# A change to a kernel

A Trainium2 kernel in raw Bass. Each change is traced through the code before it is run; then its result is given, and at the end why.

## The inputs

From the reference program:

~~~python
D_MODEL = 1024
BATCH = 1
SEQ = 256
DEPTH = 2
CHUNK = 64
N_MIXERS = 2
N_ATTN_LAYERS = (DEPTH + 1) // 2
N_REC_LAYERS = DEPTH // 2
N_HEADS = 16
HEAD_DIM = D_MODEL // N_HEADS
LEFT_CHUNKS = 8
BAND_CHUNKS = LEFT_CHUNKS + 1
BAND = BAND_CHUNKS * CHUNK
MAX_REL_DIST = 128
N_REL = 2 * MAX_REL_DIST + 1
NEG_INF = -1e30
D_RNN = D_MODEL
N_RG_BLOCKS = 8
RG_BLOCK = D_RNN // N_RG_BLOCKS
CONV_WIDTH = 4
RG_C = 8.0
D_FF = 4 * D_MODEL
RMS_EPS = 1e-6
DEPTH_2 = 1
HEAD_DIM_2 = 64
ATTN_WIDTH = D_MODEL // 2
N_ATTN_HEADS = ATTN_WIDTH // HEAD_DIM_2
N_KV_HEADS = 2
KV_WIDTH = N_KV_HEADS * HEAD_DIM_2
WINDOW = 128
BLOCK = 128
ROPE_THETA = 500000.0
ROTARY_DIM = HEAD_DIM_2 // 4
POOL_WINDOWS = (2, 4, 8, 16)
N_POOL_GROUPS = len(POOL_WINDOWS)
POOL_WIDTH = D_MODEL // 2
POOL_GROUP_WIDTH = POOL_WIDTH // N_POOL_GROUPS
MIX_WIDTH = ATTN_WIDTH + POOL_WIDTH
IN_WIDTH = ATTN_WIDTH + 2 * KV_WIDTH + POOL_WIDTH
D_FF_2 = 2816
EPS = 1e-6
_drawn_inputs = setup_inputs
def setup_inputs(seed=0):
    out = dict(first_inputs(seed))
    for name, value in second_inputs(seed + 1).items():
        if name != "x":
            out[name + "_2"] = value
    return out
def setup_inputs(seed=0):
    import zlib
    import numpy as np
    out = dict(_drawn_inputs(seed))
    spreads = {}
    factors = {'rec_b_ga': 28.226,
     'rec_b_gx': 8.0,
     'rec_b_o': 4.418,
     'sink_logits_2': 30.501,
     'ffn2_norm_2': 3.067}
    for name, (base, spread) in spreads.items():
        noise = np.random.default_rng([zlib.crc32(name.encode()), seed]).standard_normal(out[name].shape)
        drawn = base * np.exp(spread * noise) if base else spread * noise
        out[name] = jnp.asarray(drawn.astype(out[name].dtype))
    for name, factor in factors.items():
        out[name] = (out[name] * factor).astype(out[name].dtype)
    return out
~~~

## The kernel

This version passes the check below. Parts that the changes do not touch are left out, as marked.

~~~python
from dataclasses import dataclass, field
import numpy as np
import concourse.bass as bass
from concourse import mybir
F32 = mybir.dt.float32
F32R = mybir.dt.float32r
BF16 = mybir.dt.bfloat16
ACT = mybir.ActivationFunctionType
ALU = mybir.AluOpType
P = 128
S = 256
T = S // P
D = 1024
KB = D // P
EPS = 1e-6
HD = 64
# ... lines 17 to 29 left out
RING = 4
RAW = 4
LOOK = RING - 1
HALVED = 3
WARM = 32
HALF = D // 2
# ... lines 36 to 42 left out
class Ffn:
# ... lines 44 to 54 left out
    def sums(self, p, i):
        return (self.g0 if self.nu == 1 else 2 * self.g0 - G_NU2) + self.nu * p + i + 1
    def banks(self, p, i):
        b = 4 + 2 * (p % 2 if self.nu == 1 else i)
        return b, b + 1
    def ups(self, p):
        return self.n0 if p == 0 else self.n0 + self.each * p - 1
# ... lines 62 to 74 left out
def pair(ap):
    return ap.rearrange("p (b s) -> p b s", b=2)
def r32(ap):
    return ap.bitcast(F32)
def build(nc, A, out):
    def sb(name, shape, dt=F32):
        return nc.alloc_sbuf_tensor(name, shape, dt)[tuple(slice(None) for _ in shape)]
    raw = [sb(f"raw{i}", [P, PIECE]) for i in range(RAW)]
    w_hi = [sb(f"w_hi{i}", [P, PIECE], F32R) for i in range(RING)]
    w_lo = [sb(f"w_lo{i}", [P, PIECE], F32R) for i in range(RING)]
    h = sb("h", [P, T, D])
    xT = sb("xT", [P, KB, 2, S], F32R)
    xT_hi, xT_lo = xT[:, :, 0, :], xT[:, :, 1, :]
    z_hi, z_lo = sb("z_hi", [P, 3, 2 * S], F32R), sb("z_lo", [P, 3, 2 * S], F32R)
    rms = sb("rms", [P, S])
    ident, ones = sb("ident", [P, P]), sb("ones", [P, S])
    zeros = sb("zeros", [P, P], BF16)
    diag = sb("diag", [P, T, P])
    rstd, rstd2, var = sb("rstd", [P, T]), sb("rstd2", [P, T]), sb("var", [P, T])
    root = sb("root", [P, T])
    down_scale = sb("down_scale", [P, T])
    minus_half = sb("minus_half", [P, T])
    ssq, ssq2 = sb("ssq", [P, 2 * T]), sb("ssq2", [P, T])
    ncols = sum(n for _, n in VECTORS)
    cols = sb("cols", [P, ncols])
    extra = sb("extra", [P, 4 * KB])
    gate_w = sb("gate_w", [P, 2, KB, P])
    pool_w = sb("pool_w", [P, PG, P])
    tiny = sb("tiny", [P, 6, 4])
    sink = sb("sink", [P, HEADS_2])
    vbuf = sb("v", [P, T, D])
    b_o = sb("b_o", [P, D], F32R)
    both = sb("both", [P, P], F32R)
    firsts = sb("firsts", [P, 2])
    work_bytes = 47 * 1024
    work = nc.alloc_sbuf_tensor("work", [P, work_bytes // 4], F32)
    bank = [nc.alloc_psum_tensor(f"bank{i}", [P, 512], F32)[:, :] for i in range(8)]
    acc = [[bank[0], bank[1]], [bank[2], bank[3]]]
    def at(kib, *shape):
        n, o = int(np.prod(shape)), int(kib * 256)
        assert (o + n) * 4 <= work_bytes, (kib, shape)
        v = work[:, o:o + n]
        if len(shape) == 1:
            return v
        names = "abcd"[:len(shape)]
        return v.rearrange(f"p ({' '.join(names)}) -> p {' '.join(names)}", **dict(zip(names, shape)))
    col_at, c = {}, 0
    for name, n in VECTORS:
        col_at[name], c = c, c + n
    def col(name, k):
        return cols[:, col_at[name] + k:col_at[name] + k + 1]
    def vec(name, i=0):
        return cols[:, col_at[name] + i * KB:col_at[name] + (i + 1) * KB]
    sem = nc.alloc_semaphore
    landed = [sem(f"landed{i}") for i in range(RAW)]
    hi_done, lo_done, used = sem("hi_done"), sem("lo_done"), sem("used")
    landed_first = [sem(f"landed_first{i}") for i in range(HALVED)]
    hi_first, lo_first = sem("hi_first"), sem("lo_first")
    x_in = [sem(f"x_in{i}") for i in range(3)]
    landed_left, hi_left, lo_left = sem("landed_left"), sem("hi_left"), sem("lo_left")
    vec_in = [sem(f"vec_in{g}") for g in range(2)]
    in_rel, in_bias, in_gate_a, in_gate_x, in_pool_w, in_sink, in_b_o, in_norm_final, in_norm_last, \
        in_rope, in_mask2, in_pool_m = (sem(f"in_{n}") for n in (
            "rel", "bias", "gate_a", "gate_x", "pool_w", "sink", "b_o", "norm_final", "norm_last", "rope",
            "mask2", "pool_m"))
    er_out, out_done = sem("er_out"), sem("out_done")
    consts = sem("consts")
    vec_turned, cols_done = sem("vec_turned"), sem("cols_done")
    acc_done, h_added, ss_done = sem("acc_done"), sem("h_added"), sem("ss_done")
    turned, xhi_done, xlo_done = sem("turned"), sem("xhi_done"), sem("xlo_done")
    x_first = sem("x_first")
    ss_both, var_done, rstd_done, diag_done, spread_done, rms_done = (sem(n) for n in (
        "ss_both", "var_done", "rstd_done", "diag_done", "spread_done", "rms_done"))
# ... lines 148 to 153 stand in the diff
        "sp_step", "sp_exp", "er_near", "er_far", "bias_done", "v_done", "qk_left"))
    mix_hi, mix_lo = sem("mix_hi"), sem("mix_lo")
    conv_pad, x_left, y_left, conv_first, conv_tap, gates_done, r_done, ig_done, nt_done, bx_done = (sem(n) for n in (
        "conv_pad", "x_left", "y_left", "conv_first", "conv_tap", "gates_done", "r_done", "ig_done", "nt_done",
        "bx_done"))
    a_done, sq_done, m_done, mult_done, b_done, hs_done, y_done, o_done = (sem(n) for n in (
        "a_done", "sq_done", "m_done", "mult_done", "b_done", "hs_done", "y_done", "o_done"))
    bo_hi, bo_rest, bo_done = sem("bo_hi"), sem("bo_rest"), sem("bo_done")
    mix_left, pc_closed, pc_left, pool_d, d_left, v_turned, v2_done = (sem(n) for n in (
        "mix_left", "pc_closed", "pc_left", "pool_d", "d_left", "v_turned", "v2_done"))
    cos_done, lanes_done, sin_done, rope_done, pool_y = (sem(n) for n in (
        "cos_done", "lanes_done", "sin_done", "rope_done", "pool_y"))
    last_h, last_ss, last_var, last_root, last_r, last_hn, last_left, last_right = (sem(n) for n in (
        "last_h", "last_ss", "last_var", "last_root", "last_r", "last_hn", "last_left", "last_right"))
    def u_src(w, c):
        return w.rearrange("(k p) c -> p k c", p=P)[:, :, c:c + 2 * P]
    def d_src(w, r):
        return w[r:r + 2 * P, :].rearrange("(k p) c -> p k c", p=P)
    def ffn_pieces(ups, down, pairs):
        order = [u_src(w, 0) for w in ups]
        for p in range(1, pairs):
            order += [u_src(w, p * 2 * P) for w in ups]
            order.append(d_src(down, (p - 1) * 2 * P))
        return order + [d_src(down, (pairs - 1) * 2 * P)]
    def pool_src(i):
        return A["w_in2"][i * 4 * P:(i + 1) * 4 * P, 768:1280].rearrange("(k p) c -> p k c", p=P)
    def q_src(i):
        both = A["w_in2"].rearrange("(k p) c -> p k c", p=P)
        return [both[:, :, (2 * n + i) * P:(2 * n + i + 1) * P] for n in range(KV_2)]
    def heads_src(i, n):
        o = (n * 4 + 2 * i) * HD
        return A["w_out"][o:o + P, :].rearrange("(b p) c -> p b c", p=HD)
    pieces = [d_src(A["w_qkv"][:, 2 * D:3 * D], i * 2 * P) for i in range(4)]
    pieces += [u_src(A["w_qkv"], m % 2 * D + m // 2 * 2 * P) for m in range(8)]
    pieces += [d_src(A["w_o"], i * 2 * P) for i in range(4)]
    pieces += ffn_pieces([A["w1"][0]], A["w2"][0], FM0.pairs)
    pieces += [u_src(A["w_in"], m * 2 * P) for m in range(8)]
    pieces += [d_src(A["rec_w_o"], i * 2 * P) for i in range(4)]
    pieces += ffn_pieces([A["w1"][1]], A["w2"][1], FM1.pairs)
    pieces += ffn_pieces([A["f1_gate"], A["f1_up"]], A["f1_down"], FF1.pairs)
    pieces += [u_src(A["w_in2"], 512), q_src(0), pool_src(0), pool_src(1), q_src(1)]
    pieces += [d_src(A["w_out"], (2 + i) * 2 * P) for i in range(2)]
    pieces += [[heads_src(i, n) for n in range(KV_2)] for i in range(2)]
    pieces += ffn_pieces([A["f2_gate"], A["f2_up"]], A["f2_down"], FF2.pairs)
    assert len(pieces) == TOTAL
    def by_channel(n, to, here, *more):
        if n in (N_MIX + 1, N_MIX + 4):
            here = here.rearrange("p (n k c) -> p k n c", n=2, c=HD)
            to, *more = (x.rearrange("p (k n c) -> p k n c", n=2, c=HD) for x in (to, *more))
        return to, here, *more
    BY_HEAD = (N_MIX + 1, N_MIX + 4, N_OUT + 2, N_OUT + 3)
    vec_rows = at(0, 2, P)
    VEC_ROWS = [P, ncols - P]
    junk, junk_first = at(0, 2 * T, HALF), at(24, 2 * T, HALF)
    turn_banks = [[bank[i] for i in {L0: (5, 6, 7, 4), X2: (6, 7, 4, 5)}.get(j, (6, 7, 0, 2))] for j in range(7)]
    MIX_BANK = {0: 0, 1: 2, 4: 0}
    spread_bank = {L0: bank[7], L1: bank[7], F1: bank[1], X2: bank[7], F2: bank[1]}
    a_ = vec("a_param")
    spp, spn, gg = extra[:, 0:KB], extra[:, KB:2 * KB], extra[:, 2 * KB:3 * KB]
    conv_bias = extra[:, 3 * KB:]
    gains = [vec("norm_mix0"), vec("norm_mlp0"), vec("norm_mix1"), vec("norm_mlp1"), gg, vec("mix_norm"),
             vec("ffn2_norm")]
    tmp, low = [at(0, 2 * S), at(2, 2 * S), at(4, 2 * S)], at(12, 2 * S)
    table, er = at(4, FAR + 1), at(5.5, ER)
    sp = [at(7 + i / 16, KB) for i in range(6)]
    qT, kT, bias = at(24, KB, S), at(32, KB, S), at(8, N_HEADS, S)
    er_dram = nc.dram_tensor("er_scratch", [N_HEADS, ER], F32, kind="Internal").ap()
    BP = S + CONV - 1
    xb, xc, rr, nt = at(4, KB, BP), at(13, KB, S), at(21, KB, S), at(29, KB, S)
    ig, sq = [at(37, 2, S), at(45, 2, S)], [at(39, 2, S), at(41, 2, S)]
    def blocks(x, p):
        return x[:, 2 * p:2 * p + 2, :]
    def rec_home(p):
# ... lines 227 to 235 left out
    pc_bank, d_bank, y_bank = [bank[1], bank[3]], [bank[1], bank[3]], [bank[2], bank[1]]
# ... lines 237 to 241 left out
    class Heads:
        def __init__(self, name, pairs, widths, q, k, v, masks, pt, homes, sinks):
# ... lines 244 to 247 left out
            self.qkhi, self.qklo, self.s, self.tm, self.nm, self.ex, self.rc, self.pn, self.tr, self.pt0, self.pt1, \
                self.pv, self.oo = (sem(f"{name}_{k}") for k in ("qkhi", "qklo", "s", "tm", "nm", "ex", "rc", "pn", "tr",
                                                                "pt0", "pt1", "pv", "o"))
            if sinks:
                self.sd, self.es, self.sa = (sem(f"{name}_{k}") for k in ("sd", "es", "sa"))
# ... lines 253 to 259 left out
        def turn_bank(self, j, hd):
            return bank[0 if not self.sinks and hd and j < 5 else 7]
# ... lines 262 to 281 left out
    def row_bcast(a, n, rows=P):
        return bass.AP(tensor=a.tensor, offset=a.offset, ap=[[0, rows], [1, n]])
    def sync(e):
        def x_part(i):
            here = slice([0, 2 * P, HALF][i], [2 * P, HALF, D][i])
            e.dma_start(h[:, :, here], A["x"].rearrange("(t p) c -> p t c", p=P)[:, :, here]).then_inc(x_in[i], 16)
        x_part(0)
        for n, src in enumerate(pieces):
            if n >= RAW:
                e.wait_ge(lo_done, n - RAW + 1)
            if n in BY_HEAD:
                for i, part in enumerate(src):
                    if n < N_OUT:
                        here = raw[n % RAW].rearrange("p (n k c) -> p n k c", n=2, k=KB)[:, i, :, :]
                    else:
                        here = raw[n % RAW][i * HD:(i + 1) * HD, :].rearrange("p (k c) -> p k c", k=2)
                    e.dma_start(here, part).then_inc(landed[n % RAW], 16)
                continue
            dst = raw[n % RAW].rearrange("p (k c) -> p k c", k=src.shape[1])
            if n == 0:
                e.dma_start(dst[:, 0, 0:HALF], src[:, 0, 0:HALF]).then_inc(landed_left, 16)
                e.dma_start(dst[:, 0, HALF:D], src[:, 0, HALF:D]).then_inc(landed_first[0], 16)
                e.dma_start(dst[:, 1, :], src[:, 1, :]).then_inc(landed[0], 16)
                x_part(1)
            elif n < HALVED:
                e.dma_start(dst[:, 0, :], src[:, 0, :]).then_inc(landed_first[n], 16)
                e.dma_start(dst[:, 1, :], src[:, 1, :]).then_inc(landed[n], 16)
                if n == 1:
                    x_part(2)
            else:
                e.dma_start(dst, src).then_inc(landed[n % RAW], 16)
        right = slice(HALF, D)
        for t in range(T):
            e.wait_ge(last_right, t + 1)
            e.dma_start(out[t * P:(t + 1) * P, right], res[:, t, right]).then_inc(out_done, 16)
        e.wait_ge(out_done, 64)
        e.wait_ge(er_out, 16)
        e.nop()
    def scalar(e):
        def hi(n):
            e.wait_ge(landed[n % RAW], 16 * (n // RAW + 1 + sum(m <= n and (n - m) % RAW == 0 for m in BY_HEAD)))
            if n >= RING:
                e.wait_ge(used, n - RING + 1)
            e.activation(*by_channel(n, w_hi[n % RING], raw[n % RAW]), ACT.Copy).then_inc(hi_done, 1)
        def hi_part(n, kk):
            here = slice(kk * D, (kk + 1) * D)
            e.wait_ge(landed[n] if kk else landed_first[n], 16)
            e.activation(w_hi[n][:, here], raw[n][:, here], ACT.Copy).then_inc(hi_done if kk else hi_first, 1)
        def hi_half(half):
            here = slice(half * HALF, (half + 1) * HALF)
            e.wait_ge(landed_first[0] if half else landed_left, 16)
            e.activation(w_hi[0][:, here], raw[0][:, here], ACT.Copy).then_inc(hi_first if half else hi_left, 1)
        def x_hi(j, k):
            e.wait_ge(turned, KB * j + k + 1)
            e.activation(xT_hi[:, k, :], turn_banks[j][k % 4][:, 0:S], ACT.Copy,
                         scale=gains[j][:, k:k + 1]).then_inc(xhi_done, 1)
        def square(j, half, t):
            if j:
                e.wait_ge(h_added, 4 * (j - 1) + 2 * half + t + 1)
            else:
                for part in ((2,) if half else (0, 1)):
                    e.wait_ge(x_in[part], 16)
            i = 2 * half + t
            e.activation((junk if j else junk_first)[:, i, :], h[:, t, half * HALF:(half + 1) * HALF], ACT.Square,
                         accum_out=ssq[:, i:i + 1]).then_inc(ss_done, 1)
        def turn(j, later):
            for t in range(T):
                square(j, 0, t)
            for k in range(4):
                x_hi(j, k)
            hi(later)
            for t in range(T):
                square(j, 1, t)
# ... lines 355 to 364 stand in the diff
                low_leaves(f, p, 0)
            e.wait_ge(z_g, f.g0 + p - G_NU2 + 1)
            e.activation(tmp[0], tmp[0], ACT.Silu).then_inc(z_s, 1)
        def z_finish(f, p):
            g, s = f.g0 + p, p % f.bufs
            if f.nu == 1 or p:
                low_leaves(f, p, f.nu - 1)
            e.wait_ge(z_f, g + 1)
            if p >= f.bufs:
                e.wait_ge(used, f.down(p - f.bufs) + 1)
            e.activation(z_hi[:, s, :], tmp[f.nu], ACT.Copy).then_inc(zhi_done, 1)
        def normed_squares():
            for t in range(T):
                e.wait_ge(hn_done, t + 1)
                e.activation(at(16 + 4 * t, D), h[:, t, :], ACT.Square, accum_out=ssq2[:, t:t + 1]).then_inc(hn_ss, 1)
        def feed_forward(f, beside=None):
            if f.nu == 2:
                low_leaves(f, 0, 0)
            if f.j != M1:
                hi(f.n0 + LOOK)
            if f.nu == 2:
                if f.j == F1:
                    normed_squares()
                low_leaves(f, 0, 1)
                hi(f.n0 + 1 + LOOK)
                gate(f, 0)
            z_finish(f, 0)
            if f.j == M1:
                hi(f.n0 + LOOK)
            for p in range(1, f.pairs):
                n = f.ups(p)
                if beside and p == 6:
                    beside()
                if n + LOOK < TOTAL:
                    hi(n + LOOK)
                if f.nu == 2:
                    gate(f, p)
                    if n + 1 + LOOK < TOTAL:
                        hi(n + 1 + LOOK)
                z_finish(f, p)
                if n + f.nu + LOOK < TOTAL:
                    hi(n + f.nu + LOOK)
        def split_qk(a, j):
            if j >= 2:
                e.wait_ge(a.s, 2 * j - 2)
            q_hi, k_hi = qk_home(a, j)[0]
            e.activation(q_hi, a.q[:, j, :], ACT.Copy).then_inc(a.qkhi, 1)
            if not a.sinks:
                e.activation(k_hi, a.key(j), ACT.Copy).then_inc(a.qkhi, 1)
        def exps(a, j, heads=(0, 1)):
            for hd in heads:
                e.wait_ge(a.sd, 4 * j + 2 * hd + 2)
                c = slice(2 * hd, 2 * hd + 2)
                e.activation(es[:, c], sd[:, c], ACT.Exp).then_inc(a.es, 1)
                e.wait_ge(a.nm, 2 * j + hd + 1)
                for t in range(T):
                    c = 2 * hd + t
                    p_ = a.pp(j, hd)[:, a.cut(t)]
                    ex = e.activation(p_, p_, ACT.Exp, bias=nm[:, c:c + 1], accum_out=sm[:, c:c + 1])
                ex.then_inc(a.ex, 1)
        def scale_weights(a, j, hd):
            e.wait_ge(a.rc, 2 * j + hd + 1)
            for t in range(T):
                c = 2 * hd + t
                p_ = a.pp(j, hd)[:, a.cut(t)]
                pn = e.activation(p_, p_, ACT.Copy, scale=rc[:, c:c + 1])
            pn.then_inc(a.pn, 1)
        def copy_turned(a, j):
            n = len(a.tiles) * P
            e.wait_ge(a.tr, 2 * j + 2)
            if j:
                e.wait_ge(a.pv, j)
# ... lines 437 to 446 left out
        def split_o(a, m):
            e.wait_ge(a.oo, 2 * m + 2)
            if m == 1:
                e.wait_ge(used, N_QK + 8)
# ... lines 451 to 475 left out
        for t in range(T):
            e.wait_ge(v_closed, t + 1)
            e.wait_ge(rstd_done, SPREAD[L0])
            for half in range(2):
                if t and half:
                    e.wait_ge(used, N_V + 4)
# ... lines 482 to 516 left out
        turn(M0, N_WO + 3 + LOOK)
        feed_forward(FM0, bias_hi)
        turn(L1, N_REC - 1 + LOOK)
        def gates(n):
            dst = bank[n % 4]
# ... lines 522 to 544 left out
        def mixed(p):
            e.wait_ge(o_done, p + 1)
            if p == 3:
                e.wait_ge(used, N_REC + 8)
# ... lines 549 to 582 left out
        turn(M1, FM1.n0 + 1)
        hi(FM1.n0 + 2)
        feed_forward(FM1)
        turn(F1, FF1.n0 - 1 + LOOK)
        feed_forward(FF1)
        turn(X2, N_MIX - 1 + LOOK)
        def pc_leave(t):
            if t == 0:
                e.wait_ge(pc_closed, 1)
            else:
                e.wait_ge(used, N_MIX + 4)
# ... lines 594 to 597 left out
        def pool_split(p, homes):
            e.wait_ge(pool_y, 2 * p + 2)
            if p:
                e.wait_ge(used, N_MIX + 5)
# ... lines 602 to 604 left out
        def o_leaves(j):
# ... lines 606 to 609 left out
            e.activation(xT_hi[:, 4 + j, :], bank[6][:, 0:S] if j else q2[:, 0, :], ACT.Copy).then_inc(mix_hi, 1)
# ... lines 611 to 613 left out
        for t in range(T):
            e.activation(v2[:, t, :], bank[7][:, t * P:(t + 1) * P], ACT.Copy).then_inc(v2_done, 1)
# ... lines 616 to 657 left out
        turn(F2, N_OUT + 3 + LOOK)
# ... lines 659 to 676 left out
    def vector(e):
# ... lines 678 to 691 left out
        def add(j, n_next, half, t):
            here = slice(half * HALF, (half + 1) * HALF)
            if (half, t) == (1, 1):
                e.wait_ge(used, n_next)
# ... lines 696 to 700 left out
        def x_lo(j, k):
# ... lines 702 to 705 left out
            e.scalar_tensor_tensor(out=xT_lo[:, k, :], in0=turn_banks[j][k % 4][:, 0:S], scalar=gains[j][:, k:k + 1],
                                   in1=r32(xT_hi[:, k, :]), op0=ALU.mult, op1=ALU.subtract).then_inc(xlo_done, 1)
# ... lines 708 to 719 left out
        def turn(j, n_next, ahead=LOOK - 1):
            if j in SCALED:
                e.wait_ge(scale_done, SCALED[j])
            for t in range(T):
                add(j, n_next, 0, t)
            for k in range(4):
                x_lo(j, k)
            for t in range(T):
                add(j, n_next, 1, t)
            for k in range(4, KB):
                x_lo(j, k)
            variance(j)
            if j == X2:
                lo(N_MIX + 1)
            lo(n_next + ahead)
            if j in SPREAD and j != F1:
                diags(j)
# ... lines 737 to 739 left out
        def sums(f, p, i, t):
            e.wait_ge(used, f.ups(p) + i + 1)
            for b, n in enumerate(f.banks(p, i)):
                e.wait_ge(z_low, 2 * f.sums(p, i) - 1 + b)
                here = slice(b * S, (b + 1) * S)
                e.tensor_tensor(t[:, here], bank[n][:, 0:S], low[:, here], ALU.add).then_inc(z_sum, 1)
            e.wait_ge(z_sum, 2 * f.sums(p, i))
        def gate(f, p):
            if p:
                sums(f, p, 0, tmp[0])
# ... lines 750 to 752 left out
        def z_finish(f, p):
            g_, s = f.g0 + p, p % f.bufs
            if f.nu == 1:
                t, z = tmp[0], tmp[1]
                sums(f, p, 0, t)
# ... lines 758 to 760 left out
            else:
                g, u, z = tmp
                if p:
                    sums(f, p, 1, u)
# ... lines 765 to 785 left out
        def feed_forward(f, beside=None):
            if f.nu == 2:
                sums(f, 0, 0, tmp[0])
# ... lines 789 to 792 left out
            if f.nu == 2:
                if f.j == F1:
                    normed_variance()
                sums(f, 0, 1, tmp[1])
# ... lines 797 to 810 left out
            for p in range(1, f.pairs):
                n = f.ups(p)
# ... lines 813 to 830 left out
        def mask_and_max(a, j, hd):
# ... lines 832 to 834 left out
            for t in range(T):
                c = 2 * hd + t
                e.tensor_tensor_reduce(a.pp(j, hd)[:, a.cut(t)], bank[4 + hd][:, a.cut(t)], a.masks(j, hd, t), 1.0, NEG,
# ... lines 838 to 860 left out
        def copy_turned(a, j):
# ... lines 862 to 865 left out
            e.tensor_copy(a.pt[0][:, 0:n], bank[7][:, 0:n]).then_inc(a.pt0, 1)
        def keep_o(a, j):
            e.wait_ge(a.pv, j + 1)
            e.wait_ge(a.qklo, a.is_split(j))
            e.tensor_copy(a.q[:, j, :], bank[6][:, 0:S]).then_inc(a.oo, 1)
# ... lines 871 to 906 left out
        def qk_leave(m):
            to = (kT if m % 2 else qT)[:, m // 2 * 2:m // 2 * 2 + 2, :]
            e.wait_ge(used, N_QK + m + 1)
            e.scalar_tensor_tensor(out=to, in0=pair(bank[1 + m % 3]), scalar=1.0 if m % 2 else QSCALE,
# ... lines 911 to 917 left out
        e.tensor_copy(cols, bank[0][:, 0:ncols]).then_inc(cols_done, 1)
# ... lines 919 to 1005 left out
        turn(M0, FM0.n0)
        feed_forward(FM0, bias_split)
        turn(L1, N_REC)
        def x_pair(p):
            e.wait_ge(used, N_REC + p + 1)
            e.tensor_tensor(xb[:, 2 * p:2 * p + 2, CONV - 1:], pair(bank[4 + p % 3]), rms_pair(),
# ... lines 1012 to 1021 left out
        def y_pair(p):
            e.wait_ge(used, N_REC + 4 + p + 1)
            e.tensor_tensor(xb[:, 2 * p:2 * p + 2, 0:S], pair(bank[[5, 6, 7, 4][p]]), rms_pair(),
# ... lines 1025 to 1095 left out
        turn(M1, FM1.n0, 1)
        lo(FM1.n0 + 2)
        feed_forward(FM1)
        turn(F1, FF1.n0)
        feed_forward(FF1)
        turn(X2, N_MIX)
        def mix_leave(m, dst, scale=1.0):
            e.wait_ge(used, N_MIX + m + 1)
            e.scalar_tensor_tensor(out=dst, in0=pair(bank[MIX_BANK[m]]), scalar=scale, in1=rms_pair(), op0=ALU.mult,
# ... lines 1105 to 1127 left out
        def o_rest(j):
            e.wait_ge(mix_hi, 13 + j)
            e.tensor_tensor(xT_lo[:, 4 + j, :], bank[6][:, 0:S] if j else q2[:, 0, :], r32(xT_hi[:, 4 + j, :]),
# ... lines 1131 to 1181 left out
        turn(F2, FF2.n0)
# ... lines 1183 to 1185 left out
        for t in range(T):
            for half in range(2):
                if (t, half) == (1, 1):
                    e.wait_ge(used, TOTAL)
# ... lines 1190 to 1201 left out
            e.wait_ge(last_root, t + 1)
            e.reciprocal(rstd[:, t:t + 1], root[:, t:t + 1]).then_inc(last_r, 1)
            e.wait_ge(last_r, t + 1)
            e.wait_ge(last_hn, t + 1)
            e.tensor_scalar(res[:, t, HALF:], hn[:, t, HALF:], rstd[:, t:t + 1], None, ALU.mult).then_inc(last_right, 1)
    def gpsimd(e):
        def rstds(j):
            e.wait_ge(var_done, j + 1)
            e.tensor_tensor(rstd, var, minus_half, ALU.pow).then_inc(rstd_done, 1)
        e.memset(zeros, 0.0).then_inc(consts, 1)
        e.memset(ident, 0.0).then_inc(consts, 1)
        e.wait_ge(consts, 2)
        e.affine_select(out=ident, in_=ident, compare_op=ALU.not_equal, fill=1.0, base=0, pattern=[[-1, P]],
                        channel_multiplier=1).then_inc(consts, 1)
        e.memset(ones, 1.0).then_inc(consts, 1)
        e.memset(minus_half, -0.5).then_inc(consts, 1)
        e.dma_start(table[0:N_HEADS, :], A["rel"]).then_inc(in_rel, 16)
        e.wait_ge(er_near, 1)
        e.wait_ge(er_far, 1)
        e.dma_start(er_dram, er[0:N_HEADS, :]).then_inc(er_out, 16)
        e.wait_ge(consts, 5)
        rstds(L0)
        e.wait_ge(er_out, 16)
        e.dma_start(bias, bass.AP(tensor=er_dram.tensor, offset=0, ap=[[1, P], [ER, N_HEADS], [1, S]])).then_inc(
            in_bias, 16)
        e.wait_ge(in_bias, 16)
        e.memset(bias[0:CHUNK, :, 0:CHUNK], NEG).then_inc(bias_done, 1)
        e.wait_ge(var_done, M0 + 1)
        e.dma_start(gate_w[:, 0], A["w_ga"].rearrange("n c e -> c n e")).then_inc(in_gate_a, 16)
        e.dma_start(gate_w[:, 1], A["w_gx"].rearrange("n c e -> c n e")).then_inc(in_gate_x, 16)
        e.dma_start(pool_w, A["pool_w"].rearrange("n c e -> c n e")).then_inc(in_pool_w, 16)
        e.dma_start(sink, row_bcast(A["sink"], HEADS_2)).then_inc(in_sink, 16)
        e.dma_start(bo_raw, row_bcast(A["b_o"], D)).then_inc(in_b_o, 16)
        rstds(L1)
        def bx(p):
            e.wait_ge(ig_done, 2 * p + 2)
            e.tensor_tensor(blocks(xc, p), blocks(xc, p), ig[p % 2], ALU.mult).then_inc(bx_done, 1)
        def squares(p):
            e.wait_ge(a_done, 2 * p + 2)
            if p >= 2:
                e.wait_ge(m_done, p - 1)
            e.tensor_tensor(sq[p % 2], blocks(rr, p), blocks(rr, p), ALU.mult).then_inc(sq_done, 1)
        for p in range(4):
            bx(p)
        for p in range(4):
            squares(p)
        e.wait_ge(var_done, M1 + 1)
        e.dma_start(nf, row_bcast(A["norm_final"], D)).then_inc(in_norm_final, 16)
        rstds(F1)
        e.wait_ge(hn_var, 1)
        e.tensor_tensor(rstd2, var, minus_half, ALU.pow).then_inc(hn_rstd, 1)
        e.dma_start(cs_t, A["rope"]).then_inc(in_rope, 16)
        e.dma_start(mask2, A["mask2"]).then_inc(in_mask2, 16)
        e.dma_start(pool_m, A["pool_m"]).then_inc(in_pool_m, 16)
        rstds(X2)
        rstds(F2)
        e.dma_start(nf, row_bcast(A["norm_last"], D)).then_inc(in_norm_last, 16)
    def tensor(e):
        def split(n):
            e.wait_ge(hi_done, n + 1)
            e.wait_ge(lo_done, n + 1)
        def u_block(n, k, dst):
            whi = w_hi[n % RING].rearrange("p (k c) -> p k c", k=KB)
            wlo = w_lo[n % RING].rearrange("p (k c) -> p k c", k=KB)
            for b in range(2):
                o, cut = dst[:, b * S:(b + 1) * S], slice(b * P, (b + 1) * P)
                e.matmul(o, whi[:, k, cut], xT_hi[:, k, :], start=(k == 0 and b == 0), stop=False,
                         skip_group_check=True)
                e.matmul(o, whi[:, k, cut], xT_lo[:, k, :], start=False, stop=False, skip_group_check=True)
                last = e.matmul(o, wlo[:, k, cut], xT_hi[:, k, :], start=False, stop=(k == KB - 1),
                                skip_group_check=True)
            return last
# ... lines 1274 to 1281 stand in the diff
                last = e.matmul(bank[i][:, 0:S], wlo[:, k, b * P:(b + 1) * P], xT_hi[:, k, :], start=False,
                                stop=(k == KB - 1), skip_group_check=True)
            return last
        def wide_piece(n, banks, inside=None):
            e.wait_ge(hi_done, n + 1)
            for k in range(KB):
                wide_high(n, k, banks)
            e.wait_ge(lo_done, n + 1)
            for k in range(KB):
                mm = wide_low(n, k, banks)
                if k == KB - 1:
                    mm.then_inc(used, 1)
                if inside and k in inside:
# ... lines 1295 to 1309 stand in the diff
            for k in range(KB):
                mm = u_block(n, k, dst)
                if k == KB - 1:
                    mm.then_inc(used, 1)
                if between and k in between:
                    between[k]()
        def d_part(n, lhs, t, kks, halves, first=False, last=False):
            whi = w_hi[n % RING].rearrange("p (k c) -> p k c", k=2)
            wlo = w_lo[n % RING].rearrange("p (k c) -> p k c", k=2)
            for kk in kks:
                xhi, xlo = lhs(kk, t)
                for x, ws in ((xhi, (whi, wlo)), (xlo, (whi,))):
                    for w in ws:
                        for half in halves:
                            mm = e.matmul(acc[t][half], x, w[:, kk, half * 512:(half + 1) * 512],
                                          start=(first and kk == 0 and x is xhi and w is whi),
                                          stop=(last and kk == 1 and x is xlo), skip_group_check=True)
            return mm
        def d_piece(n, lhs, first=False):
            split(n)
            d_part(n, lhs, 0, (0, 1), (0, 1), first)
            d_part(n, lhs, 1, (0, 1), (0, 1), first).then_inc(used, 1)
        def from_xT(i):
            return lambda kk, t: (xT_hi[:, 2 * i + kk, t * P:(t + 1) * P], xT_lo[:, 2 * i + kk, t * P:(t + 1) * P])
        def from_z(s):
            return lambda kk, t: (z_hi[:, s, kk * S + t * P:kk * S + (t + 1) * P],
                                  z_lo[:, s, kk * S + t * P:kk * S + (t + 1) * P])
        def turn(j, k):
            for t in range(T):
                if j:
                    e.wait_ge(h_added, 4 * (j - 1) + 2 * (k // 4) + t + 1)
                else:
                    e.wait_ge(x_in[min(k // 2, 2)], 16)
                if t == 0 and k >= 4:
                    e.wait_ge(xlo_done, KB * j + k - 3)
                tr = e.transpose(turn_banks[j][k % 4][:, t * P:(t + 1) * P], h[:, t, k * P:(k + 1) * P], ident)
            tr.then_inc(turned, 1)
        def closing(two, j, rest=None):
            n2, lhs2 = two
            split(n2)
            for t in range(T):
                d_part(n2, lhs2, t, (0, 1), (0,), last=True).then_inc(acc_done, 1)
            if rest:
                rest()
                for k in range(4):
                    turn(j, k)
            d_part(n2, lhs2, 0, (0, 1), (1,), last=True).then_inc(acc_done, 1)
            if not rest:
                for k in range(4):
                    turn(j, k)
            d_part(n2, lhs2, 1, (0, 1), (1,), last=True).then_inc(used, 1)
        def closing_tokens(one, two, closed, halves=(0, 1)):
            (n1, lhs1), (n2, lhs2) = one, two
            d_part(n1, lhs1, 1, (0, 1), halves).then_inc(used, 1)
            d_part(n2, lhs2, 1, (0, 1), (0,), last=True).then_inc(closed, 1)
            d_part(n2, lhs2, 1, (0, 1), (1,), last=True).then_inc(used, 1)
        def first_u_piece(j, n, dst):
            split(n)
            for k in range(KB):
                e.wait_ge(xlo_done, KB * j + k + 1)
                mm = u_block(n, k, dst)
                if k == 1:
                    for i in range(4, KB):
                        turn(j, i)
            mm.then_inc(used, 1)
        def spread(j):
            for t in range(T):
                e.wait_ge(diag_done, 2 * SPREAD[j] - 1 + t)
                sp_ = e.matmul(spread_bank[j][:, t * P:(t + 1) * P], ones[:, 0:P], diag[:, t, :], start=True, stop=True)
            sp_.then_inc(spread_done, 1)
        def feed_forward(f, j_next):
            def ups(p, between=None):
                for i in range(f.nu):
                    before = p - 2 if f.nu == 1 else p - 1
                    if before >= 0:
                        e.wait_ge(z_sum, 2 * f.sums(before, i))
                    wide_piece(f.ups(p) + i, f.banks(p, i), between if i == 0 else None)
# ... lines 1387 to 1389 left out
            first_wide_piece(f.j, f.n0, f.banks(0, 0))
            for i in range(1, f.nu):
                wide_piece(f.n0 + i, f.banks(0, i))
            for p in range(1, f.pairs - 1):
                ups(p, {7 if f.j == F1 else 0: lambda: spread(f.j)} if p == 1 and f.nu == 2 else None)
# ... lines 1395 to 1397 left out
            ups(p)
# ... lines 1399 to 1409 left out
            else:
# ... lines 1411 to 1413 left out
                closing(two, j_next, lambda: d_part(*one, 1, (0, 1), (1,)).then_inc(used, 1))
        def scores(a, j):
# ... lines 1416 to 1419 left out
            for t in range(T):
                w, tok = a.widths[t], slice(t * P, (t + 1) * P)
                for i, (q, k) in enumerate(((q_hi, k_hi), (q_hi, k_lo), (q_lo, k_hi))):
                    for hd in range(2):
                        r = slice(hd * HD, (hd + 1) * HD)
                        mm = e.matmul(bank[4 + hd][:, a.cut(t)], q[r, tok], k[r, 0:w], start=(i == 0), stop=(i == 2))
                        if (t, i) == (T - 1, 2):
                            mm.then_inc(a.s, 1)
        def turn_weights(a, j, hd):
            e.wait_ge(a.pn, 2 * j + hd + 1)
            dst = a.turn_bank(j, hd)
            if hd and dst is bank[7]:
# ... lines 1432 to 1439 left out
        def apply_normed(a, j):
# ... lines 1441 to 1446 left out
            for kt in range(T):
                mine = [i for i, (_, kk) in enumerate(a.tiles) if kk == kt]
                here, to = slice(mine[0] * P, (mine[-1] + 1) * P), slice(a.tiles[mine[0]][0] * P, S)
                for hd in range(2):
                    mm = e.matmul(bank[6][hd * HD:(hd + 1) * HD, to], a.v[:, kt, a.values(j, hd)], a.pt[hd][:, here],
                                  start=(kt == 0), stop=(kt == T - 1), skip_group_check=True)
            mm.then_inc(a.pv, 1)
        e.wait_ge(consts, 1)
        for i in range(WARM):
            e.matmul(bank[3][:, 0:P], zeros, zeros, start=True, stop=True)
        e.wait_ge(consts, 3)
        for g in range(2):
            rows = VEC_ROWS[g]
            e.wait_ge(vec_in[g], 16)
            e.transpose(bank[0][:, g * P:g * P + rows], vec_rows[0:rows, g, :], ident[0:rows, 0:rows]).then_inc(
                vec_turned, 1)
        for k in range(2):
            turn(L0, k)
        def v_products(n, kk, halves, x_low, w_low, first):
            x, w = (xT_lo if x_low else xT_hi)[:, 2 * n + kk, :], (w_lo if w_low else w_hi)[n]
            for t in range(T):
                for half in halves:
                    o = kk * D + half * HALF
                    mm = e.matmul(acc[t][half], x[:, t * P:(t + 1) * P], w[:, o:o + HALF], start=first, stop=False,
                                  skip_group_check=True)
            return mm
        def v_part(n, kk, halves, high, low):
# ... lines 1474 to 1479 left out
            e.wait_ge(xlo_done, KB * L0 + 2 * n + kk + 1)
# ... lines 1481 to 1486 left out
        for k in range(2, 4):
            turn(L0, k)
        v_part(0, 1, (0, 1), (hi_done, 1), (lo_done, 1)).then_inc(used, 1)
        for k in range(4, KB):
            turn(L0, k)
        v_part(1, 0, (0, 1), (hi_first, 2), (lo_first, 2))
        v_part(1, 1, (0, 1), (hi_done, 2), (lo_done, 2)).then_inc(used, 1)
        one, two = (N_V + 2, from_xT(2)), (N_V + 3, from_xT(3))
        e.wait_ge(xlo_done, KB * L0 + KB)
# ... lines 1496 to 1501 left out
        def qk_piece(m, steps=()):
            n, dst = N_QK + m, bank[1 + m % 3]
# ... lines 1504 to 1507 left out
            for k in range(KB):
                mm = u_block(n, k, dst)
                if k == KB - 1:
                    mm.then_inc(used, 1)
# ... lines 1512 to 1532 left out
        d_part(N_WO, from_z(2), 1, (0, 1), (0, 1), True).then_inc(used, 1)
# ... lines 1534 to 1540 left out
        d_part(N_WO + 1, from_xT(1), 1, (0, 1), (0, 1)).then_inc(used, 1)
# ... lines 1542 to 1551 left out
        d_part(*one, 1, (0, 1), (1,)).then_inc(used, 1)
# ... lines 1553 to 1555 left out
        def gates(n):
            dst = bank[n % 4]
# ... lines 1558 to 1562 left out
        first_u_piece(L1, N_REC, bank[4])
        u_piece(N_REC + 1, bank[5], {3: lambda: spread(L1)})
        e.wait_ge(in_gate_a, 16)
        e.wait_ge(in_gate_x, 16)
        for m, dst, beside in ((2, bank[6], {1: 0, 6: 2}), (3, bank[4], {6: 4}), (4, bank[5], {6: 6}), (5, bank[6], {})):
# ... lines 1568 to 1571 left out
        u_piece(N_REC + 6, bank[7])
        e.wait_ge(x_left, 4)
        u_piece(N_REC + 7, bank[4])
# ... lines 1575 to 1577 left out
        for t in range(T):
            for half in range(2):
                r = slice(32 * (2 * t + half), 32 * (2 * t + half) + 2)
                e.matmul(acc[t][half], both[r, :], b_o[r, half * HALF:(half + 1) * HALF], start=True, stop=False,
                         skip_group_check=True)
# ... lines 1583 to 1591 left out
        closing(two, M1, lambda: d_part(*one, 1, (0, 1), (1,)).then_inc(used, 1))
        feed_forward(FM1, F1)
        feed_forward(FF1, X2)
        def pc_part(i, t, kks):
            n = N_MIX + 2 + i
            whi = w_hi[n % RING].rearrange("p (k c) -> p k c", k=4)
            wlo = w_lo[n % RING].rearrange("p (k c) -> p k c", k=4)
            tok = slice(t * P, (t + 1) * P)
            for kk in kks:
                k = 4 * i + kk
                e.matmul(pc_bank[t], xT_hi[:, k, tok], whi[:, kk, :], start=(k == 0), stop=False, skip_group_check=True)
                e.matmul(pc_bank[t], xT_hi[:, k, tok], wlo[:, kk, :], start=False, stop=False, skip_group_check=True)
                mm = e.matmul(pc_bank[t], xT_lo[:, k, tok], whi[:, kk, :], start=False, stop=(k == KB - 1),
                              skip_group_check=True)
            return mm
        def turn_v():
            e.wait_ge(mix_left, 1)
            e.wait_ge(rms_done, SPREAD[X2])
            for t in range(T):
                e.transpose(bank[7][:, t * P:(t + 1) * P], kv[:, S + t * P:S + (t + 1) * P], ident).then_inc(
                    v_turned, 1)
        def pool_means(p):
            e.wait_ge(in_pool_m, 16)
            e.wait_ge(pc_left, 2)
            for i in range(2):
                g = 2 * p + i
                e.matmul(d_bank[p][:, i * S:i * S + BAND1], pcT[:, 0, g * P:(g + 1) * P], pool_m[:, 0, g, 0:BAND1],
                         start=True, stop=False, skip_group_check=True)
                mm = e.matmul(d_bank[p][:, i * S + BAND0:(i + 1) * S], pcT[:, 1, g * P:(g + 1) * P],
                              pool_m[:, 1, g, BAND0:], start=False, stop=True, skip_group_check=True)
            mm.then_inc(pool_d, 1)
# ... lines 1623 to 1628 left out
        first_u_piece(X2, N_MIX, bank[MIX_BANK[0]])
        u_piece(N_MIX + 1, bank[MIX_BANK[1]], {2: lambda: spread(X2), 6: turn_v})
# ... lines 1631 to 1633 left out
        pc_part(0, 1, range(4)).then_inc(used, 1)
# ... lines 1635 to 1637 left out
        pc_part(1, 1, range(4)).then_inc(used, 1)
# ... lines 1639 to 1643 left out
        u_piece(N_MIX + 4, bank[MIX_BANK[4]], {
# ... lines 1645 to 1656 left out
        d_part(N_OUT, from_z(2), 0, (0, 1), (1,), True).then_inc(used, 1)
# ... lines 1658 to 1663 left out
        d_part(N_OUT + 1, from_xT(1), 1, (0, 1), (1,)).then_inc(used, 1)
# ... lines 1665 to 1675 left out
        d_part(*one, 1, (0, 1), (1,)).then_inc(used, 1)
# ... lines 1677 to 1751 left out
~~~

## The check

Each version is built for the chip and then run in the instruction-level simulator with its race detector on. The run must end, and the outputs must be finite and agree with the reference within bounds. A version can fail by a data race, a semaphore race, a deadlock, NaN or inf, wrong values, a read of memory that it has not written, or a refusal by the build. The simulator fills memory that was never written with NaN and refuses most reads of bytes that still belong to an earlier tile.

## Change 1, to the kernel above

~~~diff
--- before.py
+++ after.py
@@ -148,6 +148,7 @@
     hn_done, hn_ss, hn_var, hn_rstd, rstd_both = (sem(n) for n in ("hn_done", "hn_ss", "hn_var", "hn_rstd", "rstd_both"))
     v_closed, last_closed = sem("v_closed"), sem("last_closed")
     z_f, zhi_done, zlo_done = sem("z_f"), sem("zhi_done"), sem("zlo_done")
+    wide_done = sem("wide_done")
     z_g, z_s, z_low, z_sum = sem("z_g"), sem("z_s"), sem("z_low"), sem("z_sum")
     scale_done = sem("scale_done")
     sp_step, sp_exp, er_near, er_far, bias_done, v_done, qk_left = (sem(n) for n in (
@@ -355,10 +356,10 @@
             for k in range(4, KB):
                 x_hi(j, k)
         def low_leaves(f, p, i):
-            e.wait_ge(used, f.ups(p) + i + 1)
             if f.sums(p, i) > 1:
                 e.wait_ge(z_sum, 2 * f.sums(p, i) - 2)
             for b, n in enumerate(f.banks(p, i)):
+                e.wait_ge(wide_done, 2 * f.sums(p, i) - 1 + b)
                 e.activation(low[:, b * S:(b + 1) * S], bank[n][:, S:2 * S], ACT.Copy).then_inc(z_low, 1)
         def gate(f, p):
             if p:
@@ -1274,8 +1275,10 @@
         def wide_high(n, k, banks):
             whi = w_hi[n % RING].rearrange("p (k c) -> p k c", k=KB)
             for b, i in enumerate(banks):
-                e.matmul(bank[i], whi[:, k, b * P:(b + 1) * P], xT[:, k, :, :].rearrange("p b s -> p (b s)"),
-                         start=(k == 0), stop=False, skip_group_check=True)
+                mm = e.matmul(bank[i], whi[:, k, b * P:(b + 1) * P], xT[:, k, :, :].rearrange("p b s -> p (b s)"),
+                              start=(k == 0), stop=False, skip_group_check=True)
+                if k == KB - 1:
+                    mm.then_inc(wide_done, 1)
         def wide_low(n, k, banks):
             wlo = w_lo[n % RING].rearrange("p (k c) -> p k c", k=KB)
             for b, i in enumerate(banks):
@@ -1295,15 +1298,13 @@
                     inside[k]()
         def first_wide_piece(j, n, banks):
             split(n)
-            for g in range(2):
-                for k in range(4 * g, 4 * g + 4):
-                    e.wait_ge(xlo_done, KB * j + k + 1)
-                    wide_high(n, k, banks)
-                    if k == 1:
-                        for i in range(4, KB):
-                            turn(j, i)
-                for k in range(4 * g, 4 * g + 4):
-                    mm = wide_low(n, k, banks)
+            for k in range(KB):
+                e.wait_ge(xlo_done, KB * j + k + 1)
+                wide_high(n, k, banks)
+                mm = wide_low(n, k, banks)
+                if k == 1:
+                    for i in range(4, KB):
+                        turn(j, i)
             mm.then_inc(used, 1)
         def u_piece(n, dst, between=None):
             split(n)
~~~

### Trace

1. The diff, hunk by hunk.
 - Hunk 1 allocates a new semaphore, `wide_done`.
 - Hunk 2, `low_leaves` on the scalar queue, drops `e.wait_ge(used, f.ups(p) + i + 1)` and adds, per bank, `e.wait_ge(wide_done, 2 * f.sums(p, i) - 1 + b)` before the copy of `bank[n][:, S:2 * S]` into `low`.
 - Hunk 3, `wide_high` on the tensor queue, adds `mm.then_inc(wide_done, 1)` on the k = 7 matmul of each of the two banks.
 - Hunk 4, `first_wide_piece`, replaces two groups of four (high, then low) by one loop of eight in which `wide_high` and `wide_low` alternate. The transposes for k = 4..7 still follow k = 1.

2. Count of `wide_done`. Each wide piece raises it by 2: bank b = 0 first, then b = 1, both at k = 7. Only `wide_high` increments it, on one queue, and matmuls complete in program order. The wait uses `f.sums(p, i)`, a one-based index.
 - With nu = 1, g0 = 0, p = 0 the index is 1, so the waits are 1 and 2. At p = 1 they are 3 and 4.
 - With nu = 2 the index is 2·g0 − G_NU2 + 2p + i + 1, two pieces per p, and the same expression numbers `z_low` and `z_sum`, which also advance by two per piece.
 - The middle and last trips keep that step. The definition of G_NU2 is left out, but the existing `z_low` waits use the identical index with the identical two increments per piece.
 The count closes, and no other increment can meet the wait.

3. Are the values in columns S:2S final at `wide_done`? `wide_high` multiplies by all of `xT[:, k, :, :]`, 512 columns: 0:256 take the high half, 256:512 the low half. `wide_low` writes `bank[i][:, 0:S]` only. After the k = 7 high matmul of bank b nothing else in the piece writes 256:512 of that bank. By bytes, the scalar copy reads complete sums, so the numbers are right if the access itself is clean.

4. Is the access clean, given that the bank is still being written? Take `wide_piece`, for instance p = 1 of FM0, banks (6, 7):
 - the tensor queue issues `wide_high(n, 7, banks)`: bank 6, `wide_done` to 3; bank 7, `wide_done` to 4;
 - then `e.wait_ge(lo_done, n + 1)` and eight rounds of `wide_low`, each writing `bank[6][:, 0:S]` and `bank[7][:, 0:S]`, 16 matmuls in all, and only the last raises `used`.
 The scalar queue runs `low_leaves(f, 1, 0)`: `z_sum` >= 2 (the previous piece's sums), then `wide_done` >= 3, then reads `bank[6][:, S:2 * S]` on all 128 partitions. Nothing in that path waits for any `wide_low`. The old wait `used` >= ups + i + 1 was what put the copy behind the final `wide_low`.
 One bank is 2 KiB per partition, 512 fp32 values, so columns 0:256 and 256:512 lie in the same bank and in the same four quadrants. The Trainium skill's PSUM page says a TensorE write and a ScalarE read in one bank and quadrant collide even at disjoint columns, that the hardware does not arbitrate, and that the reader mostly gets wrong data. The reordering therefore leaves the scalar read and the tensor writes unordered on one bank.

5. Could another wait order them in practice? For the first piece of F1, `low_leaves(f, 0, 0)` follows `turn(F1, ...)` on the scalar queue, which only needs `turned` and `ss` work, and the `z_sum` wait names the previous piece. `z_sum` for the current piece is raised by the vector engine after `used`, so it cannot help earlier. Scalar `hi(n)` calls wait `used` at n − RING + 1, but for n = `f.n0 + LOOK` that is `f.n0`, the count before the current piece closes. No line puts the copy after the current piece's last `wide_low`.
 The opposite order, tensor waiting on scalar inside the piece, is absent too: `wide_low` waits for `lo_done` only.

6. The first wide piece: now k = 7 high for banks 4 and 5, then k = 7 low for banks 4 and 5. After `wide_done` for bank 4, the high of bank 5 and the low of bank 4 are still to come, so the window is short but open. The copy of bank 4 can meet the last low write of bank 4. For bank 5 the window contains both low matmuls. In `wide_piece` the window is far wider, 16 matmuls of 256 columns.

7. Does the vector side stay safe? `sums` still waits `used` and then `z_low` for bank b before reading `bank[n][:, 0:S]`, so vector meets neither the tensor writes nor the scalar read of that bank. Reuse of a bank by a later piece waits `z_sum`, which follows `z_low`, hence the copy. `low` is overwritten only after `z_sum` >= 2·sums − 2. These close.

8. The reordered loop's arithmetic: `start=(k == 0)` in `wide_high` opens each bank first, and later matmuls go with start False, so adding low products between highs only alters rounding order. `split(n)` has both weight halves ready. `turn(j, i)` after k = 1 needs `xlo_done` up to KB·j + 4, which depends on transposes 0..3, issued earlier in `closing`. Its banks (6, 7, 0, 2) differ from 4 and 5. No cycle appears.

9. Build matters: the stored `mm` and one more semaphore are ordinary. The complete semaphore count cannot be formed from the printed lines, but one more is small beside the 256 on the core, of which some are reserved.

10. Weighing. The values, counts and waits are consistent. The one fault is ScalarE reading one half of a PSUM bank while TensorE writes the other half, unordered in every feed-forward piece, first in FM0. That is a bank conflict under the race detector. The remaining doubt is whether the detector looks by bank or only by bytes; the bytes themselves are disjoint. The forecast is a failure by data race.

Verdict before the run: it fails with a data race (chance of passing: 12 in 100).

### Result

The version failed with a data race.

~~~text
PsumBankConflict: PSUM bank conflict (core 0): Activation READ(bank4) and the earlier PE WRITE(bank4) both use PSUM bank 4, partitions 0-31, and nothing orders them: the earlier instruction is PE instruction #851 and engine Activation is only synchronized with PE instructions through #849.
Prior Instruction I-5222 :  PE Matmult out=[dt.float32@bank4_set:[[512, 128], [1, 256]]] in=[dt.float32r@xT_set+3584:[[4096, 128], [1, 256]], dt.float32r@w_lo0_set+1792:[[2048, 128], [1, 128]]] start_tensor_calc=False stop_tensor_calc=True tile_size=(128, 128) tile_position=(0, 0) 
Current Instruction I-685 : ACT Activation wait:S[wide_done]>=1 out=[dt.float32@work_set+3072:[[12032, 128], [1, 256]]] in=[dt.float32@bank4_set+256:[[512, 128], [1, 256]], 0, 1, 0] func=ActivationFunctionType.Copy  update:S[z_low]++1
~~~

## Trying a fix

Step 6 found this: PE #849 is bank 4's k = 7 high matmul, which raises `wide_done` to 1; #851 (I-5222, `w_lo0_set+1792`) is bank 4's last low, unordered against Activation I-685. `wide_low` must wait for both `z_low` copies, in either kind of wide piece.

~~~diff
--- before.py
+++ after.py
@@ -1273,4 +1273,5 @@
                                 skip_group_check=True)
             return last
+        wides = []
         def wide_high(n, k, banks):
             whi = w_hi[n % RING].rearrange("p (k c) -> p k c", k=KB)
@@ -1280,4 +1281,7 @@
                 if k == KB - 1:
                     mm.then_inc(wide_done, 1)
+            if k == KB - 1:
+                wides.append(n)
+                e.wait_ge(z_low, 2 * len(wides))
         def wide_low(n, k, banks):
             wlo = w_lo[n % RING].rearrange("p (k c) -> p k c", k=KB)
~~~

Each wide piece now hands both banks to the scalar copies after its k = 7 highs and takes them back at `z_low` = 2 per piece, before any further low write. The tally should equal `sums`, since `z_low` and `wide_done` follow that order. The printed scalar waits ahead of `low_leaves` need only earlier pieces, so no cycle is visible. Left-out vector lines, `bias_hi`, or a read of a group before its stop could still fail. Chance of passing: 84 in 100.

The patched version deadlocked.

~~~text
DeadlockException: Deadlock detected!
simulate(): machine quiescent with 13 timeline(s) still parked — deadlock:
  Core 0: PE waits for ACT, ACT waits for DVE, DVE waits for PE.
  Core 0: PE is stuck at I-8009 (EventSemaphore, just before kernel.py:1289): z_low (Sem163) is 68 and must be >= 70. ACT I-1367 (Activation, kernel.py:363) would add 1, but comes 5 instructions after I-1359, where ACT is stuck; 83 more instructions would add to it.
  Core 0: ACT is stuck at I-1359 (Activation, kernel.py:368): z_g (Sem161) is 0 and must be >= 1. DVE I-3256 (TensorTensor, kernel.py:753) would add 1, but comes 2 instructions after I-3253, where DVE is stuck; 21 more instructions would add to it.
  Core 0: DVE is stuck at I-3253 (Ten
~~~

### A second try, on top of the first

The first try's cause stands: its bank conflict no longer shows, but its patch fell short. FM0 and FM1 passed through. At F1 `z_low` is 68, so both pieces of pair 0 are copied, and PE at `z_low` >= 70 is in the first piece of pair 1. ACT waits in `gate(f, 0)` for `z_g` >= 1, behind DVE's I-3253; the message is cut there. Likely DVE needs the scale that `spread(F1)` yields. `ups` hands that spread in as `inside` step 7, which `wide_piece` runs in the low loop, behind the new wait. The copy of pair 1 thus waits on a spread that waits on the copy. F2's step 0 has the same cycle. The spread must be issued before the wait, once the highs are in.

~~~diff
--- before.py
+++ after.py
@@ -1274,5 +1274,5 @@
             return last
         wides = []
-        def wide_high(n, k, banks):
+        def wide_high(n, k, banks, inside=None):
             whi = w_hi[n % RING].rearrange("p (k c) -> p k c", k=KB)
             for b, i in enumerate(banks):
@@ -1282,4 +1282,6 @@
                     mm.then_inc(wide_done, 1)
             if k == KB - 1:
+                for step in (inside or {}).values():
+                    step()
                 wides.append(n)
                 e.wait_ge(z_low, 2 * len(wides))
@@ -1293,5 +1295,5 @@
             e.wait_ge(hi_done, n + 1)
             for k in range(KB):
-                wide_high(n, k, banks)
+                wide_high(n, k, banks, inside)
             e.wait_ge(lo_done, n + 1)
             for k in range(KB):
@@ -1299,6 +1301,4 @@
                 if k == KB - 1:
                     mm.then_inc(used, 1)
-                if inside and k in inside:
-                    inside[k]()
         def first_wide_piece(j, n, banks):
             split(n)
~~~

The spread writes `bank[1]`, apart from banks 4 to 7, and now precedes the `z_low` wait, so DVE can finish gate 0 and ACT can reach the next copy. The risk is `diag_done` for F1: if the left-out vector lines make it wait for `used` of this very piece, PE stalls again. They should not, as the diagonals must precede gate 0, which precedes that piece's sums. Later pairs have no `inside` step. Chance of passing: 85 in 100.

The patched version passed the check.

The pass confirms that the copies and the low writes are now ordered, and that issuing `spread` first ends the deadlock; no chip run was made. That DVE waited on the spread was a guess at left-out lines, and F2's cycle was never shown. The first forecast's "need only earlier pieces" was false: the message shows ACT at `z_g` waiting for DVE and DVE waiting for PE, which stood in pair 1's first piece, and issuing that piece's spread before the wait broke the cycle. The patch cures the fault but gives up overlap of copies and low products: both copies precede the k = 7 lows, or all lows in `wide_piece`.

## Why change 1 failed

The rule that decides the first fault is in the Trainium skill's PSUM page: two engines conflict by bank and 32-partition quadrant, whatever the columns. Before the change `e.wait_ge(used, f.ups(p) + i + 1)` protected the copy, because `used` is raised on the last `wide_low` and matmuls complete in program order.

The second fault came with the first repair. Before an in-order queue begins a wait, it must have issued each of its own instructions that the awaited increment needs, directly or through a third engine.

By that page, where the two accesses overlap in time a chip raises `PSUM_COLLISION` and mostly returns wrong data to the reader.

The trace in hindsight. Step 4 decided it: the copy no longer waits for the last `wide_low` of its own piece, though both use one bank. Step 6 already described the very window in the message.

Two phrases in step 5 are false. The first is that `turn(F1, ...)` "only needs `turned` and `ss` work". Its `square` waits for `h_added`, and its `hi(later)` waits for `landed` and for `used` >= `FF1.n0 - 1`. That is still below the current piece's count, so the conclusion stands. The second is that `wide_low` waits for `lo_done` only: in `first_wide_piece` the loop also waits for `xlo_done` before each k. The last of those waits comes before the k = 7 matmul that raises `wide_done`, so it does not order the copy either.

Step 10's "unordered in every feed-forward piece" goes too far, and so does step 5's "No line puts the copy after the current piece's last `wide_low`" if it is read for all pieces. In change 1 `spread(F1)` is issued after the last `wide_low` of F1's pair 1, first piece. If gate 0 waits on that spread, as the second try inferred, the copies of that piece come after its low writes. The pieces named in the trace and in the message have no such order, so the verdict stands.

Step 2 rested on the left-out `G_NU2` for two-input blocks; the patched version passed with that numbering still in use. Step 10's doubt, bank or bytes, is settled: the checker goes by bank. The patched version keeps the alternating loop of step 8, so under the simulator that reordering is accepted together with the new wait.

To carry over. When a wait is moved earlier because the columns it reads are already final, check whether another engine still writes any part of the same PSUM bank and quadrant, since disjoint columns do not separate the accesses. If the writer is then made to wait for the reader, check that nothing the reader needs is issued behind that wait.
